# Hybrid attention layer with gated mixing and a top-4 mixture of experts

A Trainium2 kernel in raw Bass, and a series of changes to it. Each change is traced through the code, then its result is given.

The kernel normalises 256 tokens, projects them with ten weight chunks, runs sixteen attention heads of two kinds, mixes the head outputs through sigmoid gates, and then routes each token to four of 32 experts. Every engine has its own instruction stream, and named semaphores order the reuse of SBUF buffers, PSUM banks and the twelve-slot weight ring. The sync queue streams the projection and expert weights, the tensor engine transposes and multiplies, and the scalar and vector engines share the evacuation into `colsT` between `cols_act` and `cols_rd`. The expert loop gathers up to 64 tokens per expert from three bfloat16 pieces of the normalised rows, and scatters the results back into PSUM by matmul. Further passes run only when an expert holds more than 64 tokens.

## The inputs

The reference program's inputs, by name, type and shape:

~~~text
x: float32 [1, 256, 1024]
norm_mix_g: float32 [1, 1024]
w_in: float32 [1, 1024, 5120]
w_proj_sb: float32 [1, 512, 1024]
w_proj_moba: float32 [1, 512, 1024]
w_out: float32 [1, 1024, 1024]
rel_bias: float32 [32, 8]
norm_ffn_g: float32 [1, 1024]
w_router: float32 [1, 1024, 32]
b_router: float32 [1, 32]
w_gate_up: float32 [1, 32, 1024, 2048]
b_gate_up: float32 [1, 32, 2048]
w_down: float32 [1, 32, 1024, 1024]
b_down: float32 [1, 32, 1024]
norm_final_g: float32 [1024]
~~~

## The kernel

This version passes the check below. Parts that the changes do not touch are left out, as marked.

~~~python
from contextlib import ExitStack
import numpy as np
import concourse.bass as bass
from concourse import mybir
ALU = mybir.AluOpType
ACT = mybir.ActivationFunctionType
F32 = mybir.dt.float32
BF16 = mybir.dt.bfloat16
I32 = mybir.dt.int32
U32 = mybir.dt.uint32
AX_X = mybir.AxisListType.X
P = 128
HEAD_DIM = 64
REL_MAX_DIST = 128
TOP_K = 4
SWIGLU_LIMIT = 7.0
SWIGLU_ALPHA = 1.702
RMS_EPS = 1e-6
MASKED = -1.0e30
SLOTS = 64
def bucket_rows(buckets, width):
    dist = np.arange(width) - (P - 1)
    n = np.maximum(dist, 0)
    exact = buckets // 2
    ratio = np.log(np.maximum(n, 1).astype(np.float64) / exact) / np.log(REL_MAX_DIST / exact)
    large = np.minimum(exact + (ratio * (buckets - exact) + 1e-9).astype(np.int64), buckets - 1)
    bucket = np.where(n < exact, n, large)
    rows = (np.arange(buckets)[:, None] == bucket[None, :]) & (dist >= 0)[None, :]
    return rows.astype(np.float32)
def hybrid_layer(nc, x, norm_mix_g, w_in, w_proj_sb, w_proj_moba, w_out, rel_bias, norm_ffn_g,
                 w_router, b_router, w_gate_up, b_gate_up, w_down, b_down, norm_final_g,
                 bucket_onehot, out):
    D = x.shape[2]
    T = x.shape[1]
    NT = T // P
    KD = D // P
    HSB = w_proj_sb.shape[1] // HEAD_DIM
    HMB = w_proj_moba.shape[1] // HEAD_DIM
    NH = HSB + HMB
    HALF = D // 2
    E = w_router.shape[2]
    BUCKETS = rel_bias.shape[0]
    UW = bucket_onehot.shape[1]
    SCALE = HEAD_DIM ** -0.5
    RING = 12
    SLOT = 2 * D
    CH = 512
    NCH = w_in.shape[2] // CH
    TRI = 3 * P
    assert NT == 2 and KD == 8 and HSB == 8 and HMB == 8 and NCH == 10 and E == 32 and CH == HALF
    Q_SB, K_SB, V_SB, Q_MB, K_MB, V_MB = range(6)
# ... lines 52 to 65 left out
    NU = len(units)
    PLACE = {c: c % 6 for c in range(NCH)}
    LAST_UNIT = {c: max(n for n, u in enumerate(units) if u[1] == c) for c in range(NCH)}
    ctx = ExitStack()
    with ctx:
        def sb(name, shape, dt=F32):
            return ctx.enter_context(nc.sbuf_tensor(name, shape, dt))
        def sem(name):
            return ctx.enter_context(nc.semaphore(name))
        bank = [ctx.enter_context(nc.psum_tensor(f"bank{i}", [P, 512], F32)) for i in range(8)]
# ... lines 76 to 141 left out
        u_dram = nc.dram_tensor("u_scratch", (HMB, UW), F32, kind="Internal").ap()
        def chunk_w(c):
            u = PLACE[c]
            return ring[:, 2 * u:2 * u + 2, :].rearrange("p a b -> p (a b)").rearrange("p (k n) -> p k n", k=KD)
        def flat(u0, u1):
            return ring[:, 2 * u0:2 * u1, :].rearrange("p a b -> p (a b)")
# ... lines 148 to 164 left out
        u_out = sem("u_out")
        bias_in = sem("bias_in")
        ssq = sem("ssq")
        rms_var = sem("rms_var")
        rms_std = sem("rms_std")
        scaled_rd = sem("scaled_rd")
        trans_ps = sem("trans_ps")
        cols_rd = sem("cols_rd")
        cols_act = sem("cols_act")
        unit_ps = sem("unit_ps")
# ... lines 175 to 201 left out
        count_rd = sem("count_rd")
        piece_rd = sem("piece_rd")
        piece_d = sem("piece_d")
        onehot_rd = sem("onehot_rd")
        weighted_rd = sem("weighted_rd")
# ... lines 207 to 214 left out
        hT_rd = sem("hT_rd")
        gT_ps = sem("gT_ps")
        gT_rd = sem("gT_rd")
        y_rd = sem("y_rd")
        scattered = sem("scattered")
# ... lines 220 to 225 left out
        out_done = sem("out_done")
        block = ctx.enter_context(nc.Block())
        def more_passes(eng, body):
            eng.wait_ge(count_rd, 1)
            largest = eng.value_load(cnt_i[0:1, 0:1], min_val=0, max_val=T)
            with eng.Fori(1, T // SLOTS) as r:
                with eng.If(largest > r * SLOTS):
                    body(r)
        @block.sync
        def _(sp):
            xt = x[0].rearrange("(t p) d -> p t d", p=P)
            def load_chunk(c):
                sp.dma_start(chunk_w(c), w_in[0].rearrange("(k p) n -> p k n", p=P)[:, :, c * CH:(c + 1) * CH]
                             ).then_inc(chunk_in[c], 16)
            sp.dma_start(resid[:, 0, :], xt[:, 0, :]).then_inc(x_in, 16)
            sp.dma_start(resid[:, 1, :], xt[:, 1, :]).then_inc(x_in2, 16)
            sp.dma_start(grow[0:KD, :], norm_mix_g[0].rearrange("(k p) -> k p", p=P)).then_inc(small_in, 16)
            sp.dma_start(grow[KD:2 * KD, :], norm_ffn_g[0].rearrange("(k p) -> k p", p=P)).then_inc(small_in, 16)
            sp.dma_start(rel_sb[:, :], rel_bias).then_inc(small_in, 16)
            sp.dma_start(hot_sb[:, :], bucket_onehot).then_inc(small_in, 16)
            for c in range(6):
                load_chunk(c)
            for c in range(6, NCH):
                sp.wait_ge(unit_ps, LAST_UNIT[c - 6] + 1)
                load_chunk(c)
            for c, w, src in ((4, wp_sb, w_proj_sb), (5, wp_mb, w_proj_moba)):
                sp.wait_ge(unit_ps, LAST_UNIT[c] + 1)
                sp.dma_start(w, src[0].rearrange("(k p) n -> p k n", p=P)).then_inc(proj_in, 16)
            sp.wait_ge(unit_ps, LAST_UNIT[7] + 1)
            sp.dma_start(wo_sb, w_out[0].rearrange("(k p) n -> p k n", p=P)).then_inc(wout_in, 16)
            gu = w_gate_up[0].rearrange("e (k p) n -> e k p n", p=P)
            dn = w_down[0].rearrange("e (k c p) n -> e k p c n", p=P, c=2)
            def load_slot(e, s):
                if s < KD:
                    src = gu[e, s] if isinstance(e, int) else gu[bass.ds(e, 1), s].rearrange("o p n -> p (o n)")
                    sp.dma_start(ring[:, s, :], src).then_inc(slot_in[s], 16)
                else:
                    dst = ring[:, s, :].rearrange("p (c n) -> p c n", c=2)
                    src = (dn[e, s - KD] if isinstance(e, int)
                           else dn[bass.ds(e, 1), s - KD].rearrange("o p c n -> p (o c) n"))
                    sp.dma_start(dst, src).then_inc(slot_in[s], 16)
            for s in (4, 5, 6, 7):
                if s == 4:
                    sp.wait_ge(unit_ps, LAST_UNIT[9] + 1)
                load_slot(0, s)
            sp.wait_ge(out_ps, 8)
            for s in (8, 9, 10, 11):
                load_slot(0, s)
            sp.wait_ge(out_ps, 12)
            for s in (0, 1, 2, 3):
                load_slot(0, s)
            def experts(e0, done):
                with sp.Fori(e0, E) as e:
                    for s in range(RING):
                        sp.wait_ge(slot_used, (e + done) * RING + (s + 1 - RING))
                        load_slot(e, s)
            experts(1, 0)
            more_passes(sp, lambda r: experts(0, r * E))
            sp.wait_ge(out_rd, 1)
            sp.dma_start(out[0].rearrange("(t p) d -> p t d", p=P)[:, 0, :], scaled[:, 0, :]).then_inc(out_done, 16)
            sp.wait_ge(out_rd, 2)
            sp.dma_start(out[0].rearrange("(t p) d -> p t d", p=P)[:, 1, :], scaled[:, 1, :]).then_inc(out_done, 16)
            sp.wait_ge(out_done, 32)
        @block.gpsimd
        def _(pool):
            steps = [0]
            def link(ins):
                steps[0] += 1
                ins.then_inc(pool_step, 1)
                pool.wait_ge(pool_step, steps[0])
            link(nc.gpsimd.memset(ident[:, :], 0.0))
            nc.gpsimd.affine_select(out=ident[:, :], in_=ident[:, :], compare_op=ALU.not_equal, fill=1.0, base=0,
# ... lines 298 to 302 left out
            nc.gpsimd.memset(ones_bf[:, :], 1.0).then_inc(consts2, 1)
            link(nc.gpsimd.memset(before[:, :], 1.0))
            nc.gpsimd.affine_select(out=before[:, :], in_=before[:, :], compare_op=ALU.is_gt, fill=0.0, base=0,
                                    pattern=[[1, P]], channel_multiplier=-1).then_inc(consts2, 1)
            nc.gpsimd.iota(slot_no[:, :, :], pattern=[[0, 2 * NT], [1, SLOTS]], base=0, channel_multiplier=0,
                           allow_small_or_imprecise_dtypes=True).then_inc(consts2, 1)
            nc.gpsimd.iota(eno[:, :], pattern=[[1, E]], base=0, channel_multiplier=0,
                           allow_small_or_imprecise_dtypes=True).then_inc(consts2, 1)
            link(nc.gpsimd.memset(expert_row[:, :], 0.0))
            for a in range(3):
                ins = nc.gpsimd.affine_select(out=expert_row[:, :], in_=expert_row[:, :], compare_op=ALU.not_equal,
                                              fill=1.0, base=-a * E, pattern=[[-1, E + 1]], channel_multiplier=1)
                if a < 2:
                    link(ins)
            link(ins)
            def diagonal(t):
                return t.rearrange("p (b c) -> p b c", b=3)[:, 0:3:2, :]
            def mask(t, ready):
                nc.gpsimd.affine_select(out=diagonal(t), in_=diagonal(t), compare_op=ALU.is_gt, fill=0.0, base=0,
                                        pattern=[[0, 2], [1, P]], channel_multiplier=-1).then_inc(ready, 1)
            for s in range(HSB + 1):
                if s < HSB:
                    pool.wait_ge(softplus, s + 1)
                    mask(att_s[:, s % 2, :], keep_rd)
                if s >= 1:
                    pool.wait_ge(weight_raw, s)
                    mask(att_w[:, (s - 1) % 2, :], weights_rd)
            def experts(done, r):
                base = 0 if r is None else r * (E + 1)
                with pool.Fori(0, E) as e:
                    pool.wait_ge(gathered, e + (base + 1))
                    nc.gpsimd.tensor_copy(expert_sel[:, :], expert_row[:, bass.ds(e, 1)].to_broadcast([3 * E, SLOTS])
                                          ).then_inc(sel_rd, 1)
            experts(0, None)
            more_passes(pool, lambda r: experts(r * E, r))
        @block.scalar
        def _(act):
            steps = [0]
            def link(ins):
                steps[0] += 1
                ins.then_inc(act_step, 1)
                act.wait_ge(act_step, steps[0])
            def columns(n, first_bank, g0):
                for k in (2, 3, 6, 7):
                    act.wait_ge(trans_ps, n * KD + 2 * (k // 2) + 2)
                    src = bank[first_bank + k // 2][:, (k % 2) * T:(k % 2) * T + T]
                    scale = 1.0 if g0 is None else gcol[:, g0 + k:g0 + k + 1]
                    nc.scalar.activation(colsT[:, k, :], src, ACT.Copy, scale=scale).then_inc(cols_act, 1)
            def squares(t, col):
                nc.scalar.activation(scaled[:, t, :], resid[:, t, :], ACT.Square,
                                     accum_out=stat[:, col + t:col + t + 1]).then_inc(ssq, 1)
            for t, arrived in enumerate((x_in, x_in2)):
                act.wait_ge(arrived, 16)
                squares(t, 0)
            for a in range(3):
                act.dma_start(gates[a * E:(a + 1) * E, 0, :], b_gate_up[0]).then_inc(late_in, 16)
            act.dma_start(router_w[:, :, :], w_router[0].rearrange("(k p) e -> p k e", p=P)).then_inc(late_in, 16)
            act.dma_start(b_rout[:, :], b_router[0].rearrange("(e o) -> e o", o=1)).then_inc(late_in, 16)
            act.dma_start(gfin[:, :], norm_final_g.rearrange("(o d) -> o d", o=1).to_broadcast([P, D])
                          ).then_inc(late_in, 16)
            act.wait_ge(rms_var, 1)
            nc.scalar.activation(stat[:, 4:6], stat[:, 2:4], ACT.Sqrt).then_inc(rms_std, 1)
            act.wait_ge(gcol_rd, 1)
            columns(0, 2, 0)
            act.wait_ge(u_rd, 1)
            act.dma_start(u_dram, u_sb[:, :]).then_inc(u_out, 16)
            act.wait_ge(u_out, 16)
            act.dma_start(bias[:, :, :], bass.AP(tensor=u_dram.tensor, offset=0, ap=[[1, P], [UW, HMB], [1, T]])
                          ).then_inc(bias_in, 16)
            def evacuate(u):
                kind, c, j = units[u]
                act.wait_ge(unit_ps, u + 1)
                src = bank[u % 2]
                if kind == "T":
                    row = {Q_SB: 0, K_SB: 4, Q_MB: 8, K_MB: 12}[c] + j
                    dst, src = qkT[:, row, :], src[:, 0:T]
                    scale = SCALE if c in (Q_SB, Q_MB) else 1.0
                elif c in (V_SB, V_MB):
                    dst, src, scale = values[:, j, (c == V_MB) * CH:(c == V_MB) * CH + CH], src[:, :], 1.0
                else:
                    if c == 6 and j == 0:
                        act.wait_ge(piece_d, 1)
                    dst, src, scale = gates[:, j, (c - 6) * CH:(c - 5) * CH], src[:, :], 1.0
                nc.scalar.activation(dst, src, ACT.Copy, scale=scale).then_inc(unit_rd, 1)
            for u in range(lead):
                evacuate(u)
            for s in range(NH + 1):
                if s < HSB:
                    act.wait_ge(z_ps, s + 1)
                    link(nc.scalar.activation(att_a[:, s % 2, :], bank[2 + s % 3][:, 0:TRI], ACT.Abs))
                    if s >= 2:
                        act.wait_ge(softplus, s - 1)
                    link(nc.scalar.activation(att_e[:, s % 2, :], att_a[:, s % 2, :], ACT.Exp, scale=-1.0))
                    nc.scalar.activation(att_e[:, s % 2, :], att_e[:, s % 2, :], ACT.Ln, bias=1.0).then_inc(ln_rd, 1)
                elif s < NH:
                    b = s % 2
                    act.wait_ge(score_rd, s - HSB + 1)
                    for q, (c0, c1) in enumerate(((0, P), (P, TRI))):
                        nc.scalar.activation(att_s[:, b, c0:c1], att_s[:, b, c0:c1], ACT.Exp, bias=nmx[:, b, q:q + 1],
                                             accum_out=rs[:, b, q:q + 1]).then_inc(prob_raw, 1)
                if s < NH:
                    evacuate(fill_at[s])
                h = s - 1
                if h >= 0:
                    act.wait_ge(mid_ps, h + 1)
                    if h >= 2:
# ... lines 409 to 412 left out
                    else:
                        nc.scalar.activation(att_w[:, h % 2, :], bank[6][:, 0:TRI], ACT.Copy).then_inc(probT_rd, 1)
                if s in second_at:
                    evacuate(second_at[s])
            act.wait_ge(unit_rd, NU)
            for t in range(NT):
                nc.scalar.activation(gates[:, t, :], gates[:, t, :], ACT.Sigmoid).then_inc(sigm_rd, 1)
            act.wait_ge(pv_ps, NH)
            act.dma_start(bdown_sb, b_down[0]).then_inc(late_in, 16)
            columns(1, 4, None)
            for t in range(NT):
                act.wait_ge(hres_rd, 2 * (t + 1))
                act.wait_ge(trans_ps, 2 * KD)
                squares(t, 8)
            act.wait_ge(rms_var, 2)
            nc.scalar.activation(stat[:, 12:14], stat[:, 10:12], ACT.Sqrt).then_inc(rms_std, 1)
            columns(2, 4, KD)
            nc.scalar.activation(pieces[0], scaled[:, :, :], ACT.Copy).then_inc(piece_rd, 1)
            act.wait_ge(logit_ps, 1)
            act.wait_ge(late_in, 16 * 7)
            nc.scalar.activation(logitT, bank[0][0:E, 0:T], ACT.Identity, bias=b_rout[:, 0:1]).then_inc(logit_rd, 1)
            act.wait_ge(piece_d, 2)
            nc.scalar.activation(pieces[1], res2, ACT.Copy).then_inc(piece_rd, 1)
            act.wait_ge(top_rd, 1)
            for t in range(NT):
                nc.scalar.activation(topp[:, t, 0:TOP_K], top[:, t, 0:TOP_K], ACT.Exp, bias=stat[:, 16 + t:17 + t],
                                     accum_out=stat[:, 18 + t:19 + t]).then_inc(pexp, 1)
            act.wait_ge(gateT_ps, 1)
            nc.scalar.activation(gateT, bank[1][0:E, 0:T], ACT.Copy).then_inc(gateT_rd, 1)
            act.wait_ge(piece_d, 3)
            nc.scalar.activation(pieces[2], res2, ACT.Copy).then_inc(piece_rd, 1)
            def experts(done):
                with act.Fori(0, E) as e:
                    nc.scalar.activation(stat[:, 61:62], stat[:, 6:7], ACT.Sigmoid)
                    act.wait_ge(gT_ps, e + (done + 1))
                    nc.scalar.activation(scatter_w[:, :, :], bank[6][:, 0:T].rearrange("p (t s) -> p t s", t=NT),
                                         ACT.Copy).then_inc(gT_rd, 1)
                    act.wait_ge(gate_rd, e + (done + 1))
                    nc.scalar.activation(sig_t, gate_t, ACT.Sigmoid, scale=SWIGLU_ALPHA).then_inc(sig_rd, 1)
                    act.wait_ge(hT_ps, e + (done + 1))
                    nc.scalar.activation(hT[:, :, :], bank[6][:, :].rearrange("p (c s) -> p c s", c=4), ACT.Copy
                                         ).then_inc(hT_rd, 1)
                    act.wait_ge(slot_used, (e + (done + 1)) * RING)
                    nc.scalar.activation(y_t, bank[6][:, :], ACT.Copy).then_inc(y_rd, 1)
            experts(0)
            more_passes(act, lambda r: experts(r * E))
            for t in range(NT):
                act.wait_ge(hres_rd, 5 + t)
                squares(t, 20)
            act.wait_ge(rms_var, 3)
            nc.scalar.activation(stat[:, 24:26], stat[:, 22:24], ACT.Sqrt).then_inc(rms_std, 1)
        @block.vector
        def _(dve):
            steps = [0]
            V = nc.vector
            def link(ins):
                steps[0] += 1
                ins.then_inc(dve_step, 1)
                dve.wait_ge(dve_step, steps[0])
            def variance(col, n):
                dve.wait_ge(ssq, 2 * n)
                V.tensor_scalar(stat[:, col + 2:col + 4], stat[:, col:col + 2], 1.0 / D, RMS_EPS, ALU.mult, ALU.add
                                ).then_inc(rms_var, 1)
                dve.wait_ge(rms_std, n)
                link(V.reciprocal(stat[:, col + 6:col + 8], stat[:, col + 4:col + 6]))
            def scale_rows(col):
                for t in range(NT):
                    V.tensor_scalar(scaled[:, t, :], resid[:, t, :], stat[:, col + 6 + t:col + 7 + t], None, ALU.mult
                                    ).then_inc(scaled_rd, 1)
            def columns(n, first_bank, g0):
                for k in (0, 1, 4, 5):
                    dve.wait_ge(trans_ps, n * KD + 2 * (k // 2) + 2)
                    src = bank[first_bank + k // 2][:, (k % 2) * T:(k % 2) * T + T]
                    if g0 is None:
                        V.tensor_copy(colsT[:, k, :], src).then_inc(cols_rd, 1)
                    else:
                        V.tensor_scalar(colsT[:, k, :], src, gcol[:, g0 + k:g0 + k + 1], None, ALU.mult
                                        ).then_inc(cols_rd, 1)
            dve.wait_ge(gcol_ps, 1)
            V.tensor_copy(gcol[:, :], bank[6][:, 0:2 * KD]).then_inc(gcol_rd, 1)
# ... lines 493 to 496 left out
            dve.wait_ge(u_ps, 1)
            link(V.tensor_copy(u_sb[:, :], bank[7][0:HMB, 0:UW]))
            V.memset(u_sb[:, 0:P - 1], MASKED).then_inc(u_rd, 1)
            dve.wait_ge(late_in, 16 * 6)
            whole, rest = gates[0:3 * E, 0, :], gates[0:3 * E, 1, :]
            link(V.tensor_copy(bgu[:, :], whole))
            link(V.tensor_tensor(rest, whole, bgu[:, :], ALU.subtract))
            link(V.tensor_copy(bgu[E:2 * E, :], gates[E:2 * E, 1, :]))
            link(V.tensor_copy(bgu[2 * E:3 * E, :], gates[2 * E:3 * E, 1, :]))
            link(V.tensor_tensor(gates[2 * E:3 * E, 0, :], gates[2 * E:3 * E, 1, :], bgu[2 * E:3 * E, :],
                                 ALU.subtract))
            V.tensor_copy(bgu[2 * E:3 * E, :], gates[2 * E:3 * E, 0, :]).then_inc(piece_d, 1)
            dve.wait_ge(bias_in, 16)
            for s in range(NH + 2):
                b = s % 2
# ... lines 512 to 540 left out
            for m in range(2):
                for t in range(NT):
                    for c in range(2):
# ... lines 544 to 547 left out
                        if m == 0:
                            V.tensor_copy(stat[:, 60:61], stat[:, 6:7]).then_inc(merged, 1)
                        else:
                            V.tensor_tensor(scaled[:, t, c * CH:(c + 1) * CH], gates[:, t, c * CH:(c + 1) * CH], g,
# ... lines 552 to 560 left out
            columns(2, 4, KD)
            dve.wait_ge(piece_rd, 1)
            V.tensor_tensor(res2, scaled[:, :, :], pieces[0], ALU.subtract).then_inc(piece_d, 1)
            dve.wait_ge(logit2_ps, 1)
            link(V.tensor_copy(rout[:, :, :], bank[1][:, 0:NT * E].rearrange("p (t e) -> p t e", t=NT)))
# ... lines 566 to 590 left out
            link(V.tensor_copy(gate_p[:, :, 0:E], gate_w[:, :, :]))
            dve.wait_ge(piece_rd, 2)
            V.tensor_tensor(res2, res2, pieces[1], ALU.subtract).then_inc(piece_d, 1)
            dve.wait_ge(rank_ps, 1)
            ranks = bank[2][:, 0:NT * E].rearrange("p (t e) -> p t e", t=NT)
# ... lines 596 to 601 left out
            def one_hots(col):
                return V.tensor_tensor(onehot[:, :, :], slot_no[:, :, 0:SLOTS],
                                       rank[:, :, bass.ds(col, 1)].to_broadcast([P, NT, SLOTS]), ALU.is_equal)
            def take(bank7):
                return V.tensor_tensor(xeT, bank7.rearrange("p (k s) -> p k s", k=KD),
                                       gcol[:, KD:2 * KD].rearrange("p (k o) -> p k o", o=1)
                                       .to_broadcast([P, KD, SLOTS]), ALU.mult)
            def experts(done, r):
                base = 0 if r is None else r * per_pass
                passes = 0 if r is None else r
                if r is not None:
                    dve.wait_ge(scattered, r)
                    V.tensor_scalar(slot_no[:, :, :], slot_no[:, :, :], float(SLOTS), None, ALU.add
                                    ).then_inc(pass_base, 1)
                    dve.wait_ge(pass_base, r)
                V.memset(y_t, 0.0).then_inc(y_rd, 1)
                V.memset(scatter_w[:, :, :], 0.0).then_inc(gT_rd, 1)
                one_hots(0).then_inc(onehot_rd, 1)
                dve.wait_ge(gathered, base + 1)
                take(bank[7][:, :]).then_inc(xe_rd, 1)
                with dve.Fori(0, E) as e:
                    dve.wait_ge(gathered, e + (base + 1))
                    one_hots(e + 1).then_inc(onehot_rd, 1)
                    V.tensor_tensor(onehot_w[:, :, :], slot_no[:, :, :],
                                    rank[:, :, bass.ds(e, 1)].to_broadcast([P, NT, P]), ALU.is_equal
                                    ).then_inc(pass_step, 1)
                    dve.wait_ge(pass_step, e * 3 + (done * 3 + 1))
                    dve.wait_ge(gT_rd, e + (base + 1))
                    V.tensor_tensor(onehot_g[:, :, :], onehot_w[:, :, :],
                                    gate_p[:, :, bass.ds(e, 1)].to_broadcast([P, NT, P]), ALU.mult
                                    ).then_inc(weighted_rd, 1)
                    dve.wait_ge(slot_used, (e + done) * RING + KD)
                    V.tensor_scalar(gate_t, bank[4][:, :], SWIGLU_LIMIT, None, ALU.min).then_inc(gate_rd, 1)
                    V.tensor_scalar(up_t, bank[5][:, :], SWIGLU_LIMIT, -SWIGLU_LIMIT, ALU.min, ALU.max
                                    ).then_inc(pass_step, 1)
                    dve.wait_ge(sig_rd, e + (done + 1))
                    V.tensor_tensor(sig_t, sig_t, gate_t, ALU.mult).then_inc(pass_step, 1)
                    dve.wait_ge(pass_step, e * 3 + (done * 3 + 3))
                    V.scalar_tensor_tensor(out=h_t, in0=up_t, scalar=1.0, in1=sig_t, op0=ALU.add, op1=ALU.mult
                                           ).then_inc(h_rd, 1)
                    dve.wait_ge(gathered, e + (base + 2))
                    take(bank[7][:, :]).then_inc(xe_rd, 1)
                dve.wait_ge(scattered, passes + 1)
                V.tensor_copy(stat[:, 62:63], stat[:, 6:7])
# ... lines 646 to 653 left out
            for t in range(NT):
                V.scalar_tensor_tensor(out=scaled[:, t, :], in0=resid[:, t, :], scalar=stat[:, 26 + t:27 + t],
                                       in1=gfin[:, :], op0=ALU.mult, op1=ALU.mult).then_inc(out_rd, 1)
        @block.tensor
        def _(pe):
            mm = nc.tensor.matmul
            tp = nc.tensor.transpose
            pe.wait_ge(consts, 3)
            pe.wait_ge(small_in, 64)
            tp(bank[6][:, 0:2 * KD], grow[:, :], ident[0:2 * KD, 0:2 * KD]).then_inc(gcol_ps, 1)
            mm(bank[7][0:HMB, 0:UW], rel_sb[:, :], hot_sb[:, :], start=True, stop=True).then_inc(u_ps, 1)
            def transposes(first_bank):
                for k in range(KD):
                    for t in range(NT):
                        c0 = (k % 2) * T + t * P
                        ins = tp(bank[first_bank + k // 2][:, c0:c0 + P], scaled[:, t, k * P:(k + 1) * P], ident[:, :])
                    ins.then_inc(trans_ps, 1)
            pe.wait_ge(scaled_rd, 2)
            transposes(2)
            def column(n, k):
                pe.wait_ge(cols_act if (k // 2) % 2 else cols_rd, 4 * n + 2 * (k // 4) + k % 2 + 1)
            def unit(u):
                kind, c, j = units[u]
# ... lines 677 to 753 left out
                pe.wait_ge(proj_in, 16 * 2)
                pe.wait_ge(pv_rd, 4 * (m + 1))
                for t in range(NT):
                    for c in range(2):
                        n = 4 * m + 2 * t + c
                        if n == 0:
                            pe.wait_ge(unit_rd, NU)
                        if n >= 4:
                            pe.wait_ge(merged, n - 3)
                        for k in range(4):
                            ins = mm(bank[n % 4][:, :], yT[:, 4 * m + k, t * P:(t + 1) * P],
                                     w[:, k, c * CH:(c + 1) * CH], start=k == 0, stop=k == 3)
                        ins.then_inc(out_ps, 1)
            pe.wait_ge(merged, 8)
            transposes(4)
            pe.wait_ge(wout_in, 16)
            for t in range(NT):
                for c in range(2):
                    for k in range(KD):
                        if t == c == 0:
                            column(1, k)
                        ins = mm(bank[2 * t + c][:, :], colsT[:, k, t * P:(t + 1) * P], wo_sb[:, k, c * CH:(c + 1) * CH],
                                 start=k == 0, stop=k == KD - 1)
                    ins.then_inc(out_ps, 1)
            pe.wait_ge(scaled_rd, 4)
            transposes(4)
            pe.wait_ge(late_in, 16 * 7)
            pe.wait_ge(hres_rd, 4)
            for k in range(KD):
                column(2, k)
                ins = mm(bank[0][0:E, 0:T], router_w[:, k, :], colsT[:, k, :], start=k == 0, stop=k == KD - 1)
            ins.then_inc(logit_ps, 1)
            pe.wait_ge(logit_rd, 1)
            for t in range(NT):
                ins = tp(bank[1][:, t * E:(t + 1) * E], logitT[:, t * P:(t + 1) * P], ident[0:E, 0:E])
            ins.then_inc(logit2_ps, 1)
            pe.wait_ge(routed, 1)
            rk = bank[2]
            mm(rk[:, 0:E], before[:, :], selb[:, 0, :], start=True, stop=True)
            mm(rk[:, E:2 * E], ones_bf[:, :], selb[:, 0, :], start=True, stop=False)
            mm(rk[:, E:2 * E], before[:, :], selb[:, 1, :], start=False, stop=True)
            for t in range(NT):
                ins = mm(rk[:, 2 * E:3 * E], ones_bf[:, :], selb[:, t, :], start=t == 0, stop=t == NT - 1)
            ins.then_inc(rank_ps, 1)
            for t in range(NT):
# ... lines 799 to 802 left out
            for t in range(NT):
                for c in range(2):
                    mm(bank[2 * t + c][:, :], gateT[:, t * P:(t + 1) * P], bdown_sb[:, c * CH:(c + 1) * CH], start=True,
                       stop=True)
            pe.wait_ge(piece_rd, 3)
            def gather(count):
                pe.wait_ge(onehot_rd, count)
                for k in range(KD):
                    for i in range(3):
                        for t in range(NT):
                            n = i * NT + t
                            ins = mm(bank[7][:, k * SLOTS:(k + 1) * SLOTS], pieces[i][:, t, k * P:(k + 1) * P],
                                     onehot[:, t, :], start=n == 0, stop=n == 3 * NT - 1)
                ins.then_inc(gathered, 1)
            def scatter():
                for t in range(NT):
                    for c in range(2):
                        r = slice(SLOTS * c, SLOTS * (c + 1))
                        ins = mm(bank[2 * t + c][:, :], scatter_w[r, t, :], y_t[r, :], start=False, stop=True,
                                 skip_group_check=True)
                return ins
            def experts(done, r):
                base = 0 if r is None else r * 33
                gather(base + 1)
                with pe.Fori(0, E) as e:
                    pe.wait_ge(sel_rd, e + (done + 1))
                    pe.wait_ge(xe_rd, e + (base + 1))
                    for i in range(2):
                        for c in range(2):
                            mm(bank[4 + i][SLOTS * c:SLOTS * (c + 1), :], expert_sel[:, :],
                               bgu[:, i * D + c * CH:i * D + (c + 1) * CH], start=True, stop=False)
                    for k in range(KD):
                        pe.wait_ge(slot_in[k], e * 16 + (done * 16 + 16))
                        for i in range(2):
                            for c in range(2):
                                ins = mm(bank[4 + i][SLOTS * c:SLOTS * (c + 1), :], xeT[:, k, :],
                                         ring[:, k, i * D + c * CH:i * D + (c + 1) * CH], start=False,
                                         stop=k == KD - 1)
                        ins.then_inc(slot_used, 1)
                        if k == 1:
                            pe.wait_ge(y_rd, e + (base + 1))
                            pe.wait_ge(gT_rd, e + (base + 1))
                            scatter()
                            pe.wait_ge(weighted_rd, e + (done + 1))
                            for t in range(NT):
                                ins = tp(bank[6][:, t * P:(t + 1) * P], onehot_g[:, t, :], ident[:, :])
                            ins.then_inc(gT_ps, 1)
                        if k == 4:
                            gather(e + (base + 2))
                    pe.wait_ge(gT_rd, e + (base + 2))
                    pe.wait_ge(h_rd, e + (done + 1))
                    for c in range(4):
                        ins = tp(bank[6][:, c * P:(c + 1) * P], h_t[:, c * P:(c + 1) * P], ident[:, :])
                    ins.then_inc(hT_ps, 1)
                    pe.wait_ge(hT_rd, e + (done + 1))
                    for s in range(4):
                        pe.wait_ge(slot_in[KD + s], e * 16 + (done * 16 + 16))
                        for j in range(2):
                            k = 2 * s + j
                            rows = hT[:, k % 4, SLOTS * (k // 4):SLOTS * (k // 4) + SLOTS]
                            for c in range(2):
                                ins = mm(bank[6][SLOTS * c:SLOTS * (c + 1), :], rows,
                                         ring[:, KD + s, j * D + c * CH:j * D + (c + 1) * CH], start=k == 0,
                                         stop=k == KD - 1)
                        ins.then_inc(slot_used, 1)
                pe.wait_ge(y_rd, base + 33)
                pe.wait_ge(gT_rd, base + 33)
                scatter().then_inc(scattered, 1)
            experts(0, None)
            more_passes(pe, lambda r: experts(r * E, r))
_INS = ['x', 'norm_mix_g', 'w_in', 'w_proj_sb', 'w_proj_moba', 'w_out', 'rel_bias', 'norm_ffn_g', 'w_router',
        'b_router', 'w_gate_up', 'b_gate_up', 'w_down', 'b_down', 'norm_final_g']
def kernel(**inputs):
# ... lines 876 to 881 left out
    for name, a in held.items():
        arrays[f"in_{name}_dram"] = a
        args.append(nc.dram_tensor(f"in_{name}_dram", a.shape, mybir.dt.from_np(a.dtype), kind="ExternalInput").ap())
    out = nc.dram_tensor("out_0_dram", (1, 256, 1024), F32, kind="ExternalOutput").ap()
# ... lines 886 to 889 left out
~~~

## The check

Each version is built for the chip and then run in the instruction-level simulator with its race detector on. The run must end, and the outputs must be finite and agree with the reference within bounds. A version can fail by a data race (a PSUM bank conflict among them), a semaphore race, a deadlock, NaN or inf, wrong values, a read of memory that it has not written, or a refusal by the build. The simulator fills memory that was never written with NaN and refuses most reads of bytes that still belong to an earlier tile.

## Change 1, to the kernel above

This one passes the check and is taken as given; some later changes start from it.

~~~diff
--- before.py
+++ after.py
@@ -315,6 +315,11 @@
                 if a < 2:
                     link(ins)
             link(ins)
+            pool.wait_ge(u_rd, 1)
+            pool.dma_start(u_dram, u_sb[:, :]).then_inc(u_out, 16)
+            pool.wait_ge(u_out, 16)
+            pool.dma_start(bias[:, :, :], bass.AP(tensor=u_dram.tensor, offset=0, ap=[[1, P], [UW, HMB], [1, T]])
+                          ).then_inc(bias_in, 16)
             def diagonal(t):
                 return t.rearrange("p (b c) -> p b c", b=3)[:, 0:3:2, :]
             def mask(t, ready):
@@ -364,11 +369,6 @@
             nc.scalar.activation(stat[:, 4:6], stat[:, 2:4], ACT.Sqrt).then_inc(rms_std, 1)
             act.wait_ge(gcol_rd, 1)
             columns(0, 2, 0)
-            act.wait_ge(u_rd, 1)
-            act.dma_start(u_dram, u_sb[:, :]).then_inc(u_out, 16)
-            act.wait_ge(u_out, 16)
-            act.dma_start(bias[:, :, :], bass.AP(tensor=u_dram.tensor, offset=0, ap=[[1, P], [UW, HMB], [1, T]])
-                          ).then_inc(bias_in, 16)
             def evacuate(u):
                 kind, c, j = units[u]
                 act.wait_ge(unit_ps, u + 1)
@@ -390,6 +390,8 @@
                 if s < HSB:
                     act.wait_ge(z_ps, s + 1)
                     link(nc.scalar.activation(att_a[:, s % 2, :], bank[2 + s % 3][:, 0:TRI], ACT.Abs))
+                    if s == 0:
+                        act.wait_ge(u_out, 16)
                     if s >= 2:
                         act.wait_ge(softplus, s - 1)
                     link(nc.scalar.activation(att_e[:, s % 2, :], att_a[:, s % 2, :], ACT.Exp, scale=-1.0))
~~~

## Change 2, on top of change 1

~~~diff
--- before.py
+++ after.py
@@ -768,12 +768,11 @@
                         ins.then_inc(out_ps, 1)
             pe.wait_ge(merged, 8)
             transposes(4)
+            pe.wait_ge(cols_rd, 2 * KD)
             pe.wait_ge(wout_in, 16)
             for t in range(NT):
                 for c in range(2):
                     for k in range(KD):
-                        if t == c == 0:
-                            column(1, k)
                         ins = mm(bank[2 * t + c][:, :], colsT[:, k, t * P:(t + 1) * P], wo_sb[:, k, c * CH:(c + 1) * CH],
                                  start=k == 0, stop=k == KD - 1)
                     ins.then_inc(out_ps, 1)
@@ -782,7 +781,7 @@
             pe.wait_ge(late_in, 16 * 7)
             pe.wait_ge(hres_rd, 4)
             for k in range(KD):
-                column(2, k)
+                pe.wait_ge(cols_rd, 2 * KD + k + 1)
                 ins = mm(bank[0][0:E, 0:T], router_w[:, k, :], colsT[:, k, :], start=k == 0, stop=k == KD - 1)
             ins.then_inc(logit_ps, 1)
             pe.wait_ge(logit_rd, 1)
~~~

The change replaces the tensor engine's `column(1, k)` and `column(2, k)` waits with waits on `cols_rd` alone, at `2 * KD` and `2 * KD + k + 1`. Two things are to be checked: whether the vector engine's `columns` calls raise `cols_rd` to each of these values, and whether the `colsT` columns that the scalar engine writes under `cols_act` are complete before the matmuls read them.

In the vector engine's `columns`, `for k in (0, 1, 4, 5):` adds one to `cols_rd` per column, four per round. `column` relies on that step: `4 * n + 2 * (k // 4) + k % 2 + 1` is largest for n = 2 and k = 5, where it is 12. `pe.wait_ge(cols_rd, 2 * KD)` asks for 16.

When the tensor engine arrives there, rounds 0 and 1 supply 8. The vector engine's `columns(2, 4, KD)` first needs `trans_ps` at 2 * 8 + 2 = 18, and `transposes(2)` and the first `transposes(4)` have raised it to 16. The call that would raise it further stands behind the `cols_rd` wait, and round 2 would bring only 12. `out_ps` stays at the 8 of the `m` loop, so `sp.wait_ge(out_ps, 12)` also stays shut.

Columns 2, 3, 6 and 7 of `colsT` are counted by `cols_act`, which neither matmul group waits on now. That second fault is not met, because the tensor engine stops before the first of those matmuls: a deadlock.

Verdict: it deadlocks.

Result: the version deadlocked.

~~~text
DeadlockException: Deadlock detected!
simulate(): machine quiescent with 17 timeline(s) still parked — deadlock:
  core 0 I-1012: parked on SemWait { wait: SyncWait { sync_type: semaphore, id: 159, ant_name: Some("out_ps"), wait_mode: sem_ge_imm, wait_value: Some(9), wait_reg: None }, receive_overhead_ns: 7 }
  core 0 I-1014: parked on DeviceAcquire { device: Engine { engine: DVE, component: WAIT_STAGE }, role: OTHER, parts: DeviceParts { mask: 65535, mode: 0 } }
  core 0 I-1016: parked on DeviceAcquire { device: Engine { engine: DVE, component: WAIT_STAGE }, role: OTHER, parts: DeviceParts { mask: 65535, mode: 0 } }
  core 0 I-1018: parked on DeviceAcquire { device: Engine { engine: DVE, component: WAIT_STAGE }, role: OTHER, parts: DeviceParts { mask: 65535, mode: 0 } }
[cut]
~~~

## Change 3, on top of change 1

~~~diff
--- before.py
+++ after.py
@@ -433,22 +433,20 @@
             act.wait_ge(logit_ps, 1)
             act.wait_ge(late_in, 16 * 7)
             nc.scalar.activation(logitT, bank[0][0:E, 0:T], ACT.Identity, bias=b_rout[:, 0:1]).then_inc(logit_rd, 1)
-            act.wait_ge(piece_d, 2)
-            nc.scalar.activation(pieces[1], res2, ACT.Copy).then_inc(piece_rd, 1)
+            act.wait_ge(scaled_rd, 4)
+            nc.scalar.activation(pieces[0], scaled[:, :, :], ACT.Copy).then_inc(piece_rd, 1)
             act.wait_ge(top_rd, 1)
             for t in range(NT):
                 nc.scalar.activation(topp[:, t, 0:TOP_K], top[:, t, 0:TOP_K], ACT.Exp, bias=stat[:, 16 + t:17 + t],
                                      accum_out=stat[:, 18 + t:19 + t]).then_inc(pexp, 1)
             act.wait_ge(gateT_ps, 1)
             nc.scalar.activation(gateT, bank[1][0:E, 0:T], ACT.Copy).then_inc(gateT_rd, 1)
+            act.wait_ge(piece_d, 2)
+            nc.scalar.activation(pieces[1], res2, ACT.Copy).then_inc(piece_rd, 1)
             act.wait_ge(piece_d, 3)
             nc.scalar.activation(pieces[2], res2, ACT.Copy).then_inc(piece_rd, 1)
             def experts(done):
                 with act.Fori(0, E) as e:
-                    nc.scalar.activation(stat[:, 61:62], stat[:, 6:7], ACT.Sigmoid)
-                    act.wait_ge(gT_ps, e + (done + 1))
-                    nc.scalar.activation(scatter_w[:, :, :], bank[6][:, 0:T].rearrange("p (t s) -> p t s", t=NT),
-                                         ACT.Copy).then_inc(gT_rd, 1)
                     act.wait_ge(gate_rd, e + (done + 1))
                     nc.scalar.activation(sig_t, gate_t, ACT.Sigmoid, scale=SWIGLU_ALPHA).then_inc(sig_rd, 1)
                     act.wait_ge(hT_ps, e + (done + 1))
~~~

The change adds a `pieces[0]` copy after the `logitT` activation, moves the `pieces[1]` copy behind `gateT`, and removes the filler `Sigmoid` and the `scatter_w` copy from the scalar `experts` loop. Two things are to be checked: whether `gT_rd` still reaches the counts awaited in `experts` with `scatter_w` filled, and whether each `piece_rd` count awaited elsewhere implies that the piece then read is written.

In each pass `V.memset(scatter_w[:, :, :], 0.0)` raises `gT_rd` once; the removed scalar copy supplied the other 32 counts. In trip 0 the wait for `e + (base + 1)` = 1 passes, but `pe.wait_ge(gT_rd, e + (base + 2))` asks for 2. The expert loop would stop there, but routing comes before it.

The first `pieces[0]` copy raises `piece_rd` to 1. That releases the vector engine's `V.tensor_tensor(res2, scaled[:, :, :], pieces[0], ALU.subtract)`, whose end raises `piece_d` from 1 to 2. The added copy writes `pieces[0]` again behind `logit_ps` 1 and `scaled_rd` 4. `logit_ps` follows `column(2, k)`, thus the last operation of `columns(2, 4, KD)`; the subtract comes after that. The `piece_d` wait for 2 now stands behind `gateT`, so write and read are unordered: a data race.

Both copies convert the same `scaled`, so this overlap alone puts back the values that are already there. Later, `piece_rd` 2 can release the vector engine's subtract of `pieces[1]` before its copy.

Verdict: it fails with a data race.

Result: the version failed with a data race.

~~~text
RaceCondition: Single-core race (core 0)
WRITE(qkT) without proper synchronization with prior op READ(qkT) which is DVE instruction #130, but this WRITE is only synchronized with DVE instructions through #129.
Prior Instruction I-1031 : DVE TensorTensor wait:S[piece_rd]>=1 out=[dt.float32@values_set:[[2048, 128], [1, 2048]]] in=[dt.float32@scaled_set:[[2048, 128], [1, 2048]], dt.bfloat16@qkT_set:[[8192, 128], [1, 2048]]] op=AluOpType.subtract  update:S[piece_d]++1
Current Instruction I-694 : ACT Activation wait:S[scaled_rd]>=4 out=[dt.bfloat16@qkT_set:[[8192, 128], [1, 2048]]] in=[dt.float32@scaled_set:[[2048, 128], [1, 2048]], 0, 1, 0] func=ActivationFunctionType.Copy  update:S[piece_rd]++1
~~~

## Change 4, to the kernel above

~~~diff
--- before.py
+++ after.py
@@ -238,11 +238,6 @@
                 sp.dma_start(chunk_w(c), w_in[0].rearrange("(k p) n -> p k n", p=P)[:, :, c * CH:(c + 1) * CH]
                              ).then_inc(chunk_in[c], 16)
             sp.dma_start(resid[:, 0, :], xt[:, 0, :]).then_inc(x_in, 16)
-            sp.dma_start(resid[:, 1, :], xt[:, 1, :]).then_inc(x_in2, 16)
-            sp.dma_start(grow[0:KD, :], norm_mix_g[0].rearrange("(k p) -> k p", p=P)).then_inc(small_in, 16)
-            sp.dma_start(grow[KD:2 * KD, :], norm_ffn_g[0].rearrange("(k p) -> k p", p=P)).then_inc(small_in, 16)
-            sp.dma_start(rel_sb[:, :], rel_bias).then_inc(small_in, 16)
-            sp.dma_start(hot_sb[:, :], bucket_onehot).then_inc(small_in, 16)
             for c in range(6):
                 load_chunk(c)
             for c in range(6, NCH):
@@ -342,6 +337,17 @@
                 steps[0] += 1
                 ins.then_inc(act_step, 1)
                 act.wait_ge(act_step, steps[0])
+            act.dma_start(resid[:, 1, :], x[0].rearrange("(t p) d -> p t d", p=P)[:, 1, :]).then_inc(x_in2, 16)
+            act.dma_start(grow[0:KD, :], norm_mix_g[0].rearrange("(k p) -> k p", p=P)).then_inc(small_in, 16)
+            act.dma_start(grow[KD:2 * KD, :], norm_ffn_g[0].rearrange("(k p) -> k p", p=P)).then_inc(small_in, 16)
+            act.dma_start(rel_sb[:, :], rel_bias).then_inc(small_in, 16)
+            act.dma_start(hot_sb[:, :], bucket_onehot).then_inc(small_in, 16)
+            for a in range(3):
+                act.dma_start(gates[a * E:(a + 1) * E, 0, :], b_gate_up[0]).then_inc(late_in, 16)
+            act.dma_start(router_w[:, :, :], w_router[0].rearrange("(k p) e -> p k e", p=P)).then_inc(late_in, 16)
+            act.dma_start(b_rout[:, :], b_router[0].rearrange("(e o) -> e o", o=1)).then_inc(late_in, 16)
+            act.dma_start(gfin[:, :], norm_final_g.rearrange("(o d) -> o d", o=1).to_broadcast([P, D])
+                          ).then_inc(late_in, 16)
             def columns(n, first_bank, g0):
                 for k in (2, 3, 6, 7):
                     act.wait_ge(trans_ps, n * KD + 2 * (k // 2) + 2)
@@ -354,12 +360,6 @@
             for t, arrived in enumerate((x_in, x_in2)):
                 act.wait_ge(arrived, 16)
                 squares(t, 0)
-            for a in range(3):
-                act.dma_start(gates[a * E:(a + 1) * E, 0, :], b_gate_up[0]).then_inc(late_in, 16)
-            act.dma_start(router_w[:, :, :], w_router[0].rearrange("(k p) e -> p k e", p=P)).then_inc(late_in, 16)
-            act.dma_start(b_rout[:, :], b_router[0].rearrange("(e o) -> e o", o=1)).then_inc(late_in, 16)
-            act.dma_start(gfin[:, :], norm_final_g.rearrange("(o d) -> o d", o=1).to_broadcast([P, D])
-                          ).then_inc(late_in, 16)
             act.wait_ge(rms_var, 1)
             nc.scalar.activation(stat[:, 4:6], stat[:, 2:4], ACT.Sqrt).then_inc(rms_std, 1)
             act.wait_ge(gcol_rd, 1)
@@ -443,7 +443,6 @@
             nc.scalar.activation(pieces[2], res2, ACT.Copy).then_inc(piece_rd, 1)
             def experts(done):
                 with act.Fori(0, E) as e:
-                    nc.scalar.activation(stat[:, 61:62], stat[:, 6:7], ACT.Sigmoid)
                     act.wait_ge(gT_ps, e + (done + 1))
                     nc.scalar.activation(scatter_w[:, :, :], bank[6][:, 0:T].rearrange("p (t s) -> p t s", t=NT),
                                          ACT.Copy).then_inc(gT_rd, 1)
~~~

The change issues the second `resid` load, the `small_in` loads and six `late_in` loads at the head of the scalar queue, and removes the `Sigmoid` into `stat[:, 61:62]` from the expert loop. Two things are to be checked: whether the destinations of the earlier `late_in` loads share no bytes with data still in use then, and whether nothing needs that `Sigmoid` for its result or for ordering.

In the kernel above, which passes the check, the scalar queue waits only for `x_in` and `x_in2` before it issues the six loads, and they may land at any time up to `dve.wait_ge(late_in, 16 * 6)`. `transposes(2)` reads `scaled` behind `scaled_rd` without waiting for them, so a destination shared with live data would already be unordered. The move gives up their order after the two `resid` loads and their place behind the two `squares`. The `resid` rows stay in use to the last `scalar_tensor_tensor`, and `squares` writes `scaled` and `stat`, which are read again before that `late_in` wait, so the same argument covers them.

The counts stand: six loads give 96, four give `small_in` its 64, and the second `resid` load gives `x_in2` its 16, issued before the scalar queue's first wait. The vector engine overwrites parts of `gates` only behind its `late_in` wait, and the scalar engine behind `act.wait_ge(piece_d, 1)`, which follows that.

The removed `Sigmoid` carries no `then_inc`, so no count includes it, and no printed line reads `stat[:, 61:62]`. The other activations of the trip read `bank[6]` and `gate_t`. The Trainium skill's page "ScalarE: Activation LUTs" says the back end places a table load before every activation needing one, so `sig_t` is computed correctly without it.

Verdict: it passes the check.

Result: the version passed the check.
